# A change to a kernel

A Trainium2 kernel in Tile. Each change is traced through the code before it is run; then its result is given, and at the end why.

## The inputs

From the reference program:

~~~python
D_MODEL = 1024
BATCH = 1
SEQ = 256
DEPTH = 2
N_MIXERS = 2
N_POOL_LAYERS = (DEPTH + 1) // 2
N_DN_LAYERS = DEPTH // 2
RMS_EPS = 1e-6
POOL_WINDOWS = (2, 4, 8, 16)
POOL_GROUPS = len(POOL_WINDOWS)
POOL_GROUP_DIM = D_MODEL // POOL_GROUPS
DN_HEAD_DIM = 128
DN_HEADS = D_MODEL // DN_HEAD_DIM
DN_KEY_DIM = DN_HEADS * DN_HEAD_DIM
DN_CONV = 4
DN_CHUNK = 64
DN_IN_DIM = 4 * DN_KEY_DIM + 2 * DN_HEADS
DENSE_FF = 2816
N_EXPERTS = 8
TOP_K = 2
EXPERT_FF = 3584
DEPTH_2 = 1
MEM_LEN = 256
HD = 64
SB_HEADS = 8
FOX_HEADS = 8
MEM_HEADS = 4
MEM_HD = 128
D_SB = SB_HEADS * HD
D_FOX = FOX_HEADS * HD
D_MEM = MEM_HEADS * MEM_HD
N_BRANCH = 3
D_FF = 4 * D_MODEL
BLOCK_Q = 128
EPS = 1e-6
NEG_INF = -1e30
SPLITS = (D_SB, D_SB, D_SB, D_FOX, D_FOX, D_FOX, FOX_HEADS, D_MEM, N_BRANCH * D_MODEL)
D_IN = sum(SPLITS)
_drawn_inputs = setup_inputs
def setup_inputs(seed=0):
    out = dict(first_inputs(seed))
    for name, value in second_inputs(seed + 1).items():
        if name != "x":
            out[name + "_2"] = value
    return out
def setup_inputs(seed=0):
    import zlib
    import numpy as np
    out = dict(_drawn_inputs(seed))
    spreads = {}
    factors = {'g_mix_norm_2': 5.423,
     'g_mem_norm_2': 8.0,
     'g_fox_q_2': 8.0,
     'g_fox_k_2': 8.0,
     'g_mem_q_2': 8.0,
     'g_mem_k_2': 8.0,
     'g_mlp_norm_2': 9.36}
    for name, (base, spread) in spreads.items():
        noise = np.random.default_rng([zlib.crc32(name.encode()), seed]).standard_normal(out[name].shape)
        drawn = base * np.exp(spread * noise) if base else spread * noise
        out[name] = __import__('jax').numpy.asarray(drawn.astype(out[name].dtype))
    for name, factor in factors.items():
        out[name] = (out[name] * factor).astype(out[name].dtype)
    return out
~~~

## The kernel

This version passes the check below. Parts that the changes do not touch are left out, as marked.

~~~python
import math
from contextlib import ExitStack, contextmanager, nullcontext
import numpy as np
import concourse.bass as bass
import concourse.tile as tile
from concourse import mybir
# ... lines 7 to 12 stand in the diff
AX = mybir.AxisListType
PSUM = bass.MemoryType.PSUM
D = 1024
NT = 256
KD = D // 128
FF0 = 2816
FF1 = 4096
NE = 8
FE = 3584
FC = 896
RAW_D = 3072
RAW_M = 4608
FIRST_M = (1792, 1792)
SPARE_1 = []
# ... lines 27 to 33 stand in the diff
OFF_SBQ, OFF_SBK, OFF_SBV = 0, 512, 1024
OFF_FQ, OFF_FK, OFF_FV = 1536, 2048, 2560
OFF_FL, OFF_MQ, OFF_GT = 3072, 3080, 3592
def tblk(name, c0, k=KD, w=128):
    return (name, "t", c0, k, w)
def nrow(name, r0, c0, w, k=1):
    return (name, "n", r0, c0, w, k)
# ... lines 41 to 48 left out
def plan_first():
    u = [nrow("pool_w_in", k, 0, D) for k in range(KD)]
# ... lines 51 to 53 left out
    u += [tblk("dn_w_in", 4096, KD, 16)]
    for c0 in (0, 512):
        u += [nrow("w_mem_kv_2", k, c0, 512, 2) for k in range(0, KD, 2)]
# ... lines 57 to 62 left out
    u += [nrow("dn_w_out", k, 0, D) for k in range(KD)]
    return u
def plan_moe():
    u = []
    n = NE * 4
    for i in range(n + 1):
        if i < n:
            e, c = divmod(i, 4)
            for w in ("moe_w_gate", "moe_w_up"):
                u += [(w, "e", e, k, c * FC, FC) for k in range(KD)]
        if i:
            e, c = divmod(i - 1, 4)
            u += [("moe_w_down", "e", e, c * 7 + k, 0, D) for k in range(7)]
    return u
def plan_second():
    w = "w_in_2"
    u = [tblk(w, OFF_FL, KD, 8)]
    def nat(c0):
        return [nrow(w, j, c0, 512, 2) for j in range(0, KD, 2)]
# ... lines 82 to 95 left out
    u += [nrow("w_out_2", k, 0, D) for k in range(KD)]
# ... lines 97 to 108 left out
def pack_tiles(units, cap, first=()):
    tiles, cur, n = [], [], 0
    for u in units:
        c = unit_cols(u)
        if n + c > (first[len(tiles)] if len(tiles) < len(first) else cap):
            tiles.append((cur, n))
            cur, n = [], 0
        cur.append(u)
        n += c
    tiles.append((cur, n))
    return tiles
def lay_unit(inp, u):
    w = inp[u[0]][0]
    kind = u[1]
    if kind == "t":
        _, _, c0, k, n = u
        return w[:k * 128, c0:c0 + n].reshape(k, 128, n).transpose(1, 0, 2).reshape(128, k * n)
    if kind == "n":
        _, _, r0, c0, n, k = u
# ... lines 128 to 130 left out
    _, _, e, r, c0, n = u
    return w[e, r * 128:(r + 1) * 128, c0:c0 + n]
def lay_stream(inp, units, cap, first=()):
    tiles = pack_tiles(units, cap, first)
# ... lines 135 to 172 left out
def band_const():
# ... lines 174 to 176 left out
    for g, w in enumerate((2, 4, 8, 16)):
        cnt = np.minimum(t + 1, w)
        for sc in range(2):
            d = t - (s + sc * 128)
            out[:, g, sc] = ((d >= 0) & (d < w)) * 1.0 - (d == 0) * cnt
    return out.reshape(128, 2048)
def small_cols(inp):
# ... lines 184 to 192 left out
    parts["rw"] = inp["moe_router_w"][0].reshape(KD, 128, NE).transpose(1, 0, 2).reshape(128, KD * NE)
# ... lines 194 to 198 left out
def lay_inputs(inputs):
# ... lines 200 to 204 left out
    return {
# ... lines 206 to 208 left out
        "small": np.ascontiguousarray(np.concatenate([sm[n] for n, _ in SMALL_COLS], axis=1)),
        "cst": np.concatenate([v for v in const_cols().values()], axis=1),
# ... lines 211 to 216 left out
def cs(c):
    return slice(c * 128, (c + 1) * 128)
class Stream:
    def __init__(self, kb, units, src, cap, wsp, first=(), spare=()):
        self.kb, self.src, self.cap, self.wsp = kb, src, cap, wsp
        self.raw = None
        self.tiles = pack_tiles(units, cap, first)
        self.units = units
        self.where = []
        for i, (us, n) in enumerate(self.tiles):
            c = 0
            for u in us:
                self.where.append((i, c))
                c += unit_cols(u)
        self.offs = [0]
        for _, n in self.tiles:
            self.offs.append(self.offs[-1] + n)
# ... lines 234 to 237 left out
    def load(self, pieces=1):
# ... lines 239 to 242 left out
        r = self.raw.tile([128, self.cap], F32, name="raw")
        step = n // pieces
        for c in range(0, n, step):
            ap = bass.AP(tensor=self.src.tensor, offset=self.src.offset + self.offs[i] * 128 + c,
                         ap=[[n, 128], [1, step]])
            self.kb.nc.sync.dma_start(r[:, c:c + step], ap)
        self.loaded[i] = r
        self.next_load += 1
    def nxt(self, expect=None):
        nc = self.kb.nc
        u = self.units[self.i]
        assert expect is None or u[0] == expect, (u, expect)
        t, c = self.where[self.i]
        self.i += 1
        while self.next_load <= t:
            self.load()
        n = unit_cols(u)
        raw = self.loaded[t][:, c:c + n]
        hi = self.wsp.tile([128, 1024], F32R, name="whi")
        lo = self.wsp.tile([128, 1024], F32R, name="wlo")
        eng = nc.gpsimd if self.i in self.spare else nc.vector
        with self.kb.held():
            nc.scalar.copy(hi[:, :n], raw)
            eng.tensor_tensor(lo[:, :n], raw, hi[:, :n].bitcast(F32), op=OP.subtract)
        return hi, lo
class KB:
# ... lines 269 to 276 stand in the diff
    def setup(self, wsp):
        nc, I = self.nc, self.I
        enter, pool = self.ctx.enter_context, self.pool
        self.cp = enter(pool("consts"))
        self.hp = enter(pool("hres"))
        self.gp = enter(pool("gp"))
        self.sp = enter(pool("small", 2))
# ... lines 284 to 293 left out
        self.C = {}
# ... lines 295 to 298 left out
        m = sum(w for _, w in SMALL_COLS)
        st = self.cp.tile([128, m], F32, name="smallc")
# ... lines 301 to 304 left out
        self.st = Stream(self, plan_first(), I["w_first"], RAW_D, self.wsp, spare=SPARE_1)
# ... lines 306 to 315 left out
    def row(self, i):
        g = self.gp.tile([128, D], F32, name="grow", bufs=2)
# ... lines 318 to 320 left out
    def mm3(self, out, l, r, first, last):
        mm = self.nc.tensor.matmul
        mm(out, l[0], r[0], start=first, stop=False)
        mm(out, l[0], r[1], start=False, stop=False)
        mm(out, l[1], r[0], start=False, stop=last)
    def split_ps(self, hi, lo, ps):
        self.last_hi = self.nc.scalar.copy(hi, ps)
# ... lines 328 to 339 stand in the diff
    def held(self):
        if self.pins[2] <= 0:
            yield
            return
        self.pins[2] -= 1
        with self.tc.issue_after(self.pins[0].ins), self.tc.issue_after(self.pins[1].ins):
            yield
    @contextmanager
    def behind(self):
        with self.tc.issue_after(self.last_hi.ins), self.tc.issue_after(self.last_lo.ins):
            yield
    def guess(self, y, x):
        self.nc.vector.tensor_scalar(y.bitcast(I32), x.bitcast(I32), -0.5, float(0x5F3759DF), op0=OP.mult, op1=OP.add)
    def rsqrt(self, x, pool, cols, name="rq"):
        V = self.nc.vector
# ... lines 355 to 357 left out
        for _ in range(3):
            V.tensor_tensor(t, y, y, op=OP.mult)
            V.scalar_tensor_tensor(t, t, -0.5, x, op0=OP.mult, op1=OP.mult)
            V.scalar_tensor_tensor(y, t, 1.5, y, op0=OP.add, op1=OP.mult)
        return y
    def rsqrt1(self, x, name):
        V, pool = self.nc.vector, self.sp
        m = pool.tile([128, 1], F32, name=name + "m")
        t = pool.tile([128, 1], F32, name=name + "t")
        y = pool.tile([128, 1], F32, name=name)
        self.guess(y, x)
        V.tensor_scalar(m, x, -0.5, None, op0=OP.mult)
        for _ in range(3):
            V.scalar_tensor_tensor(t, y, m, y, op0=OP.mult, op1=OP.mult)
# ... lines 372 to 388 stand in the diff
        r = r or self.r
        xn = dst or pool.tile([128, 2, D], F32, name=name)
        hi = (tpool or pool).tile([128, KD, NT], F32R, name=tname + "h")
        lo = (tpool or pool).tile([128, KD, NT], F32R, name=tname + "l")
        for c in range(2):
          with self.soon((P0, P1)[c]):
            for q in range(2):
# ... lines 396 to 403 stand in the diff
                self.split_ps(hi[:, 4 * q:4 * q + 4, c * 128:(c + 1) * 128],
                              lo[:, 4 * q:4 * q + 4, c * 128:(c + 1) * 128], p)
        return xn, (hi, lo)
    def lin_t(self, st, xT, out, name, k=KD):
        w = st.nxt(name)
        for j in range(k):
            self.mm3(out, (w[0][:, j * 128:(j + 1) * 128], w[1][:, j * 128:(j + 1) * 128]),
                     (xT[0][:, j], xT[1][:, j]), j == 0, j == k - 1)
    def rows_acc(self, ws, xs, acc, first, last):
        for c in range(2):
            for i, (w, x) in enumerate(zip(ws, xs)):
                for n in range(2):
                    self.mm3(acc[c][n], (x[0][:, c * 128:(c + 1) * 128], x[1][:, c * 128:(c + 1) * 128]),
                             (w[0][:, n * 512:(n + 1) * 512], w[1][:, n * 512:(n + 1) * 512]),
                             first and i == 0, last and i == len(ws) - 1)
    def small_n(self, st, xT, name, n, pool, ps, tag="pt"):
        nc = self.nc
        w = st.nxt(name)
        p = ps.tile([128, NT], F32, name=tag)
        for k in range(KD):
            ks = slice(k * n, (k + 1) * n)
            self.mm3(p[:n], (w[0][:, ks], w[1][:, ks]), (xT[0][:, k], xT[1][:, k]), k == 0, k == KD - 1)
        t = pool.tile([n, NT], F32, name="sm%d" % n)
        nc.scalar.copy(t, p[:n])
        p = ps.tile([128, 2, n], F32, name=tag)
        for c in range(2):
            nc.tensor.transpose(p[:, c], t[:, cs(c)], self.C["ident"][:n, :n])
        return p
    def lin_n(self, st, xT, acc, name, k=KD, group=4):
        for j in range(0, k, group):
            ws = [st.nxt(name) for _ in range(group)]
            xs = [(xT[0][:, j + i], xT[1][:, j + i]) for i in range(group)]
            self.rows_acc(ws, xs, acc, j == 0, j + group == k)
# ... lines 437 to 449 stand in the diff
        with self.pool("pl", 1) as pl, self.pool("plps", 4, space=PSUM) as ps, \
                self.pool("placc", 1, space=PSUM) as pa:
            xn, xT = self.norm_t(self.h, self.g0, pl, ps)
            acc = self.acc_tiles(pa)
            self.lin_n(st, xT, acc, "pool_w_in")
            self.rest()
# ... lines 456 to 458 left out
            nc.scalar.copy(bandr, band)
            uh = pl.tile([128, 2, D], F32R, name="uh")
            ul = pl.tile([128, 2, D], F32R, name="ul")
            for c in range(2):
                for n in range(2):
                    s = slice(n * 512, (n + 1) * 512)
                    self.split_ps(uh[:, c, s], ul[:, c, s], acc[c][n])
            mh = pl.tile([128, KD, NT], F32R, name="mh", tag="xTh")
            ml = pl.tile([128, KD, NT], F32R, name="ml", tag="xTl")
            for b in range(0, KD, 2):
                p = ps.tile([128, 2, NT], F32, name="pt")
                for r in range(2):
                    ch = slice((b + r) * 128, (b + r + 1) * 128)
                    gi = b // 2
                    for i, (u, s) in enumerate(((uh, 0), (ul, 0), (uh, 1), (ul, 1))):
# ... lines 474 to 477 left out
            wg = [st.nxt("pool_w_group") for _ in range(4)]
            for c in range(2):
                for q in range(2):
                    p = ps.tile([128, 2, NT], F32, name="pt")
                    for r in range(2):
                        gi = 2 * q + r
                        for k in range(2):
                            self.mm3(p[:, r], (mh[:, 2 * gi + k, c * 128:(c + 1) * 128],
# ... lines 486 to 493 left out
                    hs = self.h[:, c, q * 512:(q + 1) * 512]
                    nc.vector.tensor_tensor(hs, y.rearrange("p a b -> p (a b)"), hs, op=OP.add)
                self.hsum(self.h, c)
    def ffn(self, st, row, pairs, up, down, gate=None, last=False, at=-1, extra=None):
        nc, tc = self.nc, self.tc
        with self.pool("ff", 1) as pl, self.pool("ffps", 4, space=PSUM) as ps, \
                self.pool("ffacc", 1, space=PSUM) as pa:
            sq = self.last_sq
            _, xT = self.norm_t(self.h, self.row(row), pl, ps)
            if gate:
                self.hold(sq, self.last_xn, 2)
            acc = self.acc_tiles(pa)
            prev = None
            def block(name):
                p = ps.tile([128, 2, NT], F32, name="pt")
                for r in range(2):
                    self.lin_t(st, xT, p[:, r], name)
                return p
            for i in range(pairs + 1):
                cur = None
                if i == at:
                    with self.behind():
                        extra(ps)
                if i < pairs:
                    t = pl.tile([128, 2, NT], F32, name="hid", bufs=2)
                    if gate:
                        pg = block(gate)
                        nc.scalar.activation(t, pg, AF.Silu)
# ... lines 522 to 531 left out
                if prev:
                    ws = [st.nxt(down) for _ in range(2)]
                    self.rows_acc(ws, [(prev[0][:, r], prev[1][:, r]) for r in range(2)], acc, i == 1, i == pairs)
# ... lines 535 to 539 left out
            for c in range(2):
                for n in range(2):
                    sl = slice(n * 512, (n + 1) * 512)
                    nc.vector.tensor_tensor(self.h[:, c, sl], acc[c][n], self.h[:, c, sl], op=OP.add)
                    (nc.sync, nc.scalar)[n].dma_start(o[:, c, sl], self.h[:, c, sl])
    def deltanet(self, st):
        tc = self.tc
        with self.pool("dn", 1) as pl, self.pool("dnps", 2, space=PSUM) as pa, \
                self.pool("dnpm", 1, space=PSUM) as pm:
            with self.pool("dnx", 1) as px:
                _, xT = self.norm_t(self.h, self.row(2), px, pa, tpool=pl)
# ... lines 551 to 556 left out
        nc, C = self.nc, self.C
        mm = nc.tensor.matmul
        V = nc.vector
# ... lines 560 to 565 left out
        nc.scalar.activation(e, e, AF.Exp, scale=-1.0)
        V.tensor_scalar(e, e, 1.0, None, op0=OP.add)
# ... lines 568 to 584 left out
        V.tensor_tensor(ekd, p, gc, op=OP.subtract)
        nc.scalar.activation(ekd, ekd, AF.Exp)
        return beta, gd, gc, ngc, egc, ekd
    def dn_core(self, st, xT, dec, pl, wk, pa, pm):
        nc, C = self.nc, self.C
        mm = nc.tensor.matmul
        V = nc.vector
        beta, gd, gc, ngc, egc, ekd = dec
        def proj(part, hp):
            ps = pa.tile([128, 2, NT], F32, name="pt")
# ... lines 595 to 664 left out
        for hp in range(4):
            o, z = outs[hp]
            p = pa.tile([128, 4, 128], F32, name="pt")
# ... lines 668 to 672 left out
            ws = [st.nxt("dn_w_out") for _ in range(2)]
# ... lines 674 to 677 left out
        nc, V = self.nc, self.nc.vector
# ... lines 679 to 682 left out
        nc.scalar.activation(e, e, AF.Exp, scale=-1.0)
        V.tensor_scalar(u, e, 1.0, None, op0=OP.add)
        V.tensor_scalar(d, u, -1.0, None, op0=OP.add)
        V.tensor_tensor(d, e, d, op=OP.subtract)
        nc.scalar.activation(e, u, AF.Ln)
        V.reciprocal(u, u)
        V.tensor_tensor(d, d, u, op=OP.mult)
        V.tensor_tensor(e, e, d, op=OP.add)
        V.scalar_tensor_tensor(out, x, 0.0, e, op0=OP.max, op1=OP.add)
    def dn_solve(self, hp, qT, kT, wk, pm, beta, dt):
        nc, C = self.nc, self.C
        mm, V = nc.tensor.matmul, nc.vector
# ... lines 695 to 699 left out
        for i, (r, c) in enumerate(CH):
            mm(p[:, i], kT[:, r, cs(c)], kT[:, r, cs(c)], start=True, stop=True)
        N = wk.tile([128, 4, 128], F32, name="nmat", bufs=2)
        for i, (r, c) in enumerate(CH):
# ... lines 704 to 706 left out
        for i, (r, c) in enumerate(CH):
            mm(p[:, i], kT[:, r, cs(c)], qT[:, r, cs(c)], start=True, stop=True)
        QK = wk.tile([128, 4, 128], F32, name="qkd", bufs=4)
        V.tensor_tensor(QK, p, dt, op=OP.mult)
# ... lines 711 to 714 left out
        for s, Q in self.lev.items():
# ... lines 716 to 722 left out
            nc.scalar.copy(packed(T), even(p))
# ... lines 724 to 730 left out
            r = slice(0, Q.shape[2])
# ... lines 732 to 735 left out
    def dn_out(self, hp, prep, vT, wk, pm, beta, egc):
        nc, C = self.nc, self.C
        mm, V = nc.tensor.matmul, nc.vector
# ... lines 739 to 742 left out
        for i, (r, c) in enumerate(CH):
            nc.tensor.transpose(p[:, i], vT[:, r, cs(c)], C["ident"])
        v = wk.tile([128, 4, 128], F32, name="vnat", bufs=1)
        nc.scalar.copy(v, p)
# ... lines 747 to 750 left out
        for r in range(2):
            h = 2 * hp + r
            nc.scalar.activation(vn[:, 2 * r], p[:, r], AF.Copy, scale=beta[:, 0, h:h + 1])
# ... lines 754 to 757 left out
        nc.scalar.copy(S, p[:, :2])
        p = bank()
        for r in range(2):
            mm(p[:, r], kT[:, r, cs(1)], S[:, r], start=True, stop=True)
        for r in range(2):
            mm(p[:, 2 + r], qT[:, r, cs(1)], S[:, r], start=True, stop=True)
        qs = wk.tile([128, 4, 128], F32, name="qstate", tag="nmat", bufs=2)
        for r in range(2):
            h = 2 * hp + r
            nc.scalar.activation(qs[:, r], p[:, r], AF.Copy, scale=egc[:, 1, h:h + 1])
            nc.scalar.activation(qs[:, 2 + r], p[:, 2 + r], AF.Copy, scale=egc[:, 1, h:h + 1])
# ... lines 769 to 772 left out
        for r in range(2):
            h = 2 * hp + r
            nc.scalar.activation(vn[:, 2 * r + 1], p[:, r], AF.Copy, scale=beta[:, 1, h:h + 1])
# ... lines 776 to 779 left out
        for r in range(2):
            nc.scalar.copy(o[:, 2 * r], p[:, 2 * r])
            V.tensor_tensor(o[:, 2 * r + 1], p[:, 2 * r + 1], qs[:, 2 + r], op=OP.add)
        s = wk.tile([128, 4], F32, name="oss")
        for i in range(4):
            j = wk.tile([128, 128], F32, name="ojunk")
            nc.scalar.activation(j, o[:, i], AF.Square, accum_out=s[:, i:i + 1])
        V.tensor_scalar(s, s, 1.0 / 128, EPS, op0=OP.mult, op1=OP.add)
        rs = self.rsqrt(s, wk, 4, "l2r")
        V.tensor_tensor(o, o, rs[:, :, None].to_broadcast([128, 4, 128]), op=OP.mult)
        return o
    def route(self, pl, rp, ps):
        nc, tc, C, V = self.nc, self.tc, self.C, self.nc.vector
# ... lines 793 to 812 stand in the diff
            V.scalar_tensor_tensor(lg[:, c], p, self.r[c], C["rb"], op0=OP.mult, op1=OP.add)
            V.tensor_scalar(self.hn[:, c], hg[:, c], self.r[c], None, op0=OP.mult)
        rank = rp.tile([128, 2, NE], F32, name="rank")
        gt = rp.tile([128, 2, NE, NE], F32, name="gt")
        eq = rp.tile([128, 2, NE, NE], F32, name="eq")
        lb = lg[:, :, None, :].to_broadcast([128, 2, NE, NE])
        l1 = lg[:, :, :, None].to_broadcast([128, 2, NE, NE])
        V.tensor_tensor(gt, lb, l1, op=OP.is_gt)
        V.tensor_tensor(eq, lb, l1, op=OP.is_equal)
        V.tensor_tensor(eq, eq, C["lt8"].rearrange("p (a b) -> p a b", a=NE)[:, None].to_broadcast([128, 2, NE, NE]),
                        op=OP.mult)
# ... lines 824 to 851 stand in the diff
        m = self.I["mem"].rearrange("(c p) d -> p c d", p=128)
        r = {}
        for c in range(2):
            nc.sync.dma_start(mem[:, c], m[:, c])
            self.hsum(mem, c, r=r)
        _, self.mT = self.norm_t(mem, self.row(6), rp, ps, dst=mem, tname="mT", r=r)
        self.rp = rp
    def memory(self, st, pa, pm):
        nc, C = self.nc, self.C
        acc = [pm.tile([128, 512], F32, name="pn", bufs=2) for _ in range(2)]
        self.heads(self.nat512(st, self.mT, "w_mem_kv_2", acc), 4, C["mkg"], self.mk, self.rp, pa)
# ... lines 863 to 875 stand in the diff
            for j in range(4):
                for c in range(2):
                    mm(p[:, j], self.hn[:, c, (4 * q + j) * 128:(4 * q + j + 1) * 128], oh[:, c],
                       start=c == 0, stop=c == 1)
            self.split_ps(xg[0][:, 4 * q:4 * q + 4], xg[1][:, 4 * q:4 * q + 4], p)
        p = pt.tile([128, 260], F32, name="pt")
        for c in range(2):
            nc.tensor.transpose(p[:, c * 128:(c + 1) * 128], oh[:, c], C["ident"])
        for c in range(2):
            mm(p[:, 256:257], oh[:, c], self.gates[:, c, e:e + 1], start=c == 0, stop=c == 1)
        oht = wk.tile([128, 2, 128], F32R, name="oht")
        nc.scalar.copy(oht, p[:, :256].rearrange("p (c t) -> p c t", c=2))
# ... lines 888 to 901 stand in the diff
        def half(name, xg, k, w, p, last):
            for s in range(2):
                self.mm3(p[s][:, :448], (xg[0][:, k], xg[1][:, k]),
                         (w[0][:, s * 448:(s + 1) * 448], w[1][:, s * 448:(s + 1) * 448]), k == 0, k == KD - 1)
        for i in range(n + 1):
            cur = None
            if i < n:
# ... lines 909 to 911 left out
                for part, name in enumerate(("moe_w_gate", "moe_w_up")):
                    p = [pg.tile([128, 512], F32, name="gu") for _ in range(2)]
                    for k in range(KD):
                        half(name, xg, k, st.nxt(name), p, False)
                    for s in range(2):
                        hs = hid[:, s * 448:(s + 1) * 448]
                        if part == 0:
                            nc.scalar.activation(hs, p[s][:, :448], AF.Silu)
                        else:
                            V.tensor_tensor(hs, p[s][:, :448], hs, op=OP.mult)
                hT = (wk.tile([128, 7, 128], F32R, name="hTh"), wk.tile([128, 7, 128], F32R, name="hTl"))
                for j0, j1 in ((0, 4), (4, 7)):
                    p = pt.tile([128, 4, 128], F32, name="pt")
                    for j in range(j0, j1):
                        nc.tensor.transpose(p[:, j - j0], hid[:, j * 128:(j + 1) * 128], C["ident"])
                    self.split_ps(hT[0][:, j0:j1], hT[1][:, j0:j1], p[:, :j1 - j0])
                cur = (e, c, hT)
                if c == 1 and e + 1 < NE:
                    lists[e + 1] = self.gather(e + 1, wk, pt)
            if prev:
# ... lines 932 to 949 stand in the diff
                            p = pt.tile([128, 512], F32, name="pt")
# ... lines 951 to 986 stand in the diff
                V.tensor_scalar(self.h[:, c], hg[:, c], self.rsqrt1(r1[c], "r%d" % c), None, op0=OP.mult)
        return xT
    def pair_t(self, st, xT, name, pa, k=KD):
        p = pa.tile([128, 2, NT], F32, name="pt")
        for r in range(2):
            self.lin_t(st, xT, p[:, r], name, k)
        return p
    def nat512(self, st, xT, name, acc):
        for k in range(0, KD, 2):
            w = st.nxt(name)
            for c in range(2):
                cs = slice(c * 128, (c + 1) * 128)
                for r in range(2):
                    self.mm3(acc[c], (xT[0][:, k + r, cs], xT[1][:, k + r, cs]),
                             (w[0][:, r * 512:(r + 1) * 512], w[1][:, r * 512:(r + 1) * 512]),
                             k + r == 0, k + r == KD - 1)
        return acc
    def heads(self, ps2, n, gain, out, wk, ps, tag="pt", bufs=None):
        nc, V = self.nc, self.nc.vector
        w = 512 // n
        for c in range(2):
            sq = wk.tile([128, 512], F32, name="hsq", tag="e2")
            nc.scalar.activation(sq, ps2[c], AF.Square)
            s = wk.tile([128, n], F32, name="hs%d" % n)
            V.tensor_reduce(s, sq.rearrange("p (h d) -> p h d", h=n), axis=AX.X, op=OP.add)
            V.tensor_scalar(s, s, 1.0 / w, EPS, op0=OP.mult, op1=OP.add)
            r = self.rsqrt(s, wk, n, "hr%d" % n)
            V.tensor_tensor(sq.rearrange("p (h d) -> p h d", h=n), ps2[c].rearrange("p (h d) -> p h d", h=n),
                            r[:, :, None].to_broadcast([128, n, w]), op=OP.mult)
            p = ps.tile([128, 4, 128], F32, name=tag, bufs=bufs)
            for j in range(4):
                nc.tensor.transpose(p[:, j], sq[:, j * 128:(j + 1) * 128], self.C["ident"])
            nc.scalar.activation(out[:, :, cs(c)], p, AF.Copy, scale=gain)
    def mix(self, st, xT, pl, wk, pa, pm):
        nc, C, V = self.nc, self.C, self.nc.vector
        mm = nc.tensor.matmul
        mk, mv = self.mk, self.mv
        p = self.small_n(st, xT, "w_in_2", 8, pl, pm, tag="po")
        fl = pl.tile([128, 2, 8], F32, name="fl")
        V.tensor_tensor(fl, p, C["bf"][:, None, :].to_broadcast([128, 2, 8]), op=OP.add)
# ... lines 1027 to 1032 left out
        mm(p[:, 1], C["ones"], lf[:, 0], start=False, stop=True)
        nF = pl.tile([128, 2, 8], F32, name="nF")
        nc.scalar.copy(nF, p)
        def nat(t):
            for c, p in enumerate(self.nat512(st, xT, "w_in_2",
                                              [pa.tile([128, 512], F32, name="pt") for _ in range(2)])):
                nc.scalar.copy(t[:, c], p)
# ... lines 1040 to 1042 left out
        raw = pl.tile([128, 2, 2, 512], F32, name="fqk", tag="merged")
        def branch(i, o, name):
            for b in range(0, KD, 2):
                p = self.pair_t(st, xT, "w_in_2", pa)
                t = wk.tile([128, 2, NT], F32, name="gate")
                ins = nc.scalar.activation(t, p, AF.Sigmoid)
                with self.tc.issue_after(ins.ins):
                    nc.scalar.preload_act_table_set(LN_EXP)
                p = self.pair_t(st, o, name, pa, 4)
                m = merged[:, b:b + 2]
                V.tensor_tensor(t if i else m, p, t, op=OP.mult)
                if i:
                    V.tensor_tensor(m, m, t, op=OP.add)
# ... lines 1056 to 1059 left out
        for b in range(4):
            p = self.pair_t(st, xT, "w_in_2", pa)
            nc.scalar.activation(q[:, b], p[:, 0], AF.Copy, scale=0.125)
            nc.scalar.copy(k[:, b], p[:, 1])
# ... lines 1064 to 1077 left out
        self.heads(nat(pl.tile([128, 2, 512], F32, name="mqn", tag="v2", bufs=2)), 4, C["mqg"], mq, wk, pm, tag="pr", bufs=2)
# ... lines 1079 to 1081 left out
        merged = pl.tile([128, KD, NT], F32, name="merged")
# ... lines 1083 to 1087 left out
        for g in range(2):
# ... lines 1089 to 1091 left out
            ws = [st.nxt("w_out_2") for _ in range(4)]
# ... lines 1093 to 1096 left out
    def stick(self, hb, q, k, v, o, wk, pm):
        nc, C, V = self.nc, self.C, self.nc.vector
        mm = nc.tensor.matmul
        po = pm.tile([128, NT], F32, name="po")
        for r in range(2):
# ... lines 1102 to 1111 left out
            sp = wk.tile([128, 384], F32, name="sbs", tag="s2")
            V.scalar_tensor_tensor(sp, z, 0.0, e, op0=OP.max, op1=OP.add)
            d = sp.rearrange("p (a t) -> p a t", a=3)[:, 0:3:2]
            V.tensor_tensor(d, d, C["tris"][:, None, :].to_broadcast([128, 2, 128]), op=OP.mult)
# ... lines 1116 to 1127 left out
    def fox(self, hb, q, k, v, lf, nF, o, wk, pm):
        nc, C, V = self.nc, self.C, self.nc.vector
        mm = nc.tensor.matmul
        po = pm.tile([128, NT], F32, name="po")
        for r in range(2):
# ... lines 1133 to 1161 left out
            pt = wk.tile([128, 384], F32, name="fxp", tag="s2")
# ... lines 1163 to 1166 left out
    def mematt(self, hh, mq, mk, mv, o, wk, pm):
        nc, C, V = self.nc, self.C, self.nc.vector
        mm = nc.tensor.matmul
# ... lines 1170 to 1175 left out
        V.tensor_reduce(m, pz, axis=AX.X, op=OP.max)
# ... lines 1177 to 1187 left out
        pt = wk.tile([128, 2, NT], F32, name="mmp", tag="s2")
        nc.scalar.copy(pt, pT)
        po = pm.tile([128, NT], F32, name="po")
        for s in range(2):
            mm(po, mv[:, s, hh * 128:(hh + 1) * 128], pt[:, s], start=s == 0, stop=s == 1)
        self.put_o(o, hh, po, wk)
    def rare(self, pg, pt, pd):
        t = self.stm.where[self.stm.i][0]
        while self.stm.next_load < min(t + 4, len(self.stm.tiles)):
            self.stm.load()
        most = self.nc.values_load(self.cnti[0:1, 0:1], min_val=0, max_val=NT)
        with self.tc.If(most > 128):
            self.overflow(pg, pt, pd)
    def overflow(self, pg, pt, pd):
        nc, C, V = self.nc, self.C, self.nc.vector
        mm = nc.tensor.matmul
        sm = self.stm
        index = {u: i for i, u in enumerate(sm.units)}
# ... lines 1206 to 1212 left out
        misc, xg, hid, hT, y = [self.wsp.tile([128, 1024], F32, name="wlo") for _ in range(5)]
        pos = misc[:, 0:2 * NE].rearrange("p (c e) -> p c e", c=2)
        oh = misc[:, 128:384].rearrange("p (c t) -> p c t", c=2)
        oht = misc[:, 512:769]
        V.tensor_scalar(pos, self.pos[:, 0:2], -128.0, None, op0=OP.add)
        for e in range(NE):
            for c in range(2):
                V.tensor_scalar(oh[:, c], C["iota"], pos[:, c, e:e + 1], self.sel[:, c, e:e + 1],
                                op0=OP.is_equal, op1=OP.mult)
            for q in range(2):
                p = pt.tile([128, 512], F32, name="pt")
                for j in range(4):
                    for c in range(2):
                        mm(p[:, j * 128:(j + 1) * 128], self.hn[:, c, (4 * q + j) * 128:(4 * q + j + 1) * 128],
                           oh[:, c], start=c == 0, stop=c == 1)
                nc.scalar.copy(xg[:, q * 512:(q + 1) * 512], p)
            p = pt.tile([128, 260], F32, name="pt")
            for c in range(2):
                nc.tensor.transpose(p[:, c * 128:(c + 1) * 128], oh[:, c], C["ident"])
            for c in range(2):
                mm(p[:, 256:257], oh[:, c], self.gates[:, c, e:e + 1], start=c == 0, stop=c == 1)
            nc.scalar.copy(oht, p[:, :257])
            acc = [pd.tile([128, 512], F32, name="dacc") for _ in range(2)]
            for c in range(4):
                for part, name in enumerate(("moe_w_gate", "moe_w_up")):
                    p = [pg.tile([128, 512], F32, name="gu") for _ in range(2)]
                    for k in range(KD):
                        w = unit((name, "e", e, k, c * FC, FC))
                        for s in range(2):
                            mm(p[s][:, :448], xg[:, k * 128:(k + 1) * 128], w[:, s * 448:(s + 1) * 448],
                               start=k == 0, stop=k == KD - 1)
                    for s in range(2):
                        hs = hid[:, s * 448:(s + 1) * 448]
                        if part == 0:
                            nc.scalar.activation(hs, p[s][:, :448], AF.Silu)
                        else:
                            V.tensor_tensor(hs, p[s][:, :448], hs, op=OP.mult)
                for j0, j1 in ((0, 4), (4, 7)):
                    p = pt.tile([128, 512], F32, name="pt")
# ... lines 1252 to 1254 left out
                    nc.scalar.copy(hT[:, j0 * 128:j1 * 128], p[:, :(j1 - j0) * 128])
                for k in range(7):
                    w = unit(("moe_w_down", "e", e, c * 7 + k, 0, D))
                    for s in range(2):
                        mm(acc[s], hT[:, k * 128:(k + 1) * 128], w[:, s * 512:(s + 1) * 512],
                           start=c == 0 and k == 0, stop=c == 3 and k == 6)
            for s in range(2):
                ys = y[:, s * 512:(s + 1) * 512]
                nc.scalar.activation(ys, acc[s], AF.Copy, scale=oht[:, 256:257])
                for t in range(2):
                    p = pt.tile([128, 512], F32, name="pt")
                    mm(p, oht[:, t * 128:(t + 1) * 128], ys, start=True, stop=True)
                    hs = self.h[:, t, s * 512:(s + 1) * 512]
                    V.tensor_tensor(hs, p, hs, op=OP.add)
@with_exitstack
def build(ctx, tc, I, out):
    kb = KB(ctx, tc, I, out)
    kb.setup(5)
    raws = ExitStack()
    kb.st.raw = raws.enter_context(kb.pool("rawa", 3, side="right"))
    kb.start()
    kb.pool_layer(kb.st)
    with kb.pool("mkv") as mkp:
        kb.mk = mkp.tile([128, 4, NT], F32, name="mk")
        kb.mv = mkp.tile([128, 2, 512], F32, name="mv")
        kb.mems = ExitStack()
        rp = kb.mems.enter_context(kb.pool("mem", side="right"))
        kb.ffn(kb.st, 1, 11, "ffn_w_up", "ffn_w_down", gate="ffn_w_gate", at=6,
               extra=lambda ps: kb.mem_norm(rp, ps))
        kb.deltanet(kb.st)
        with kb.pool("moe") as pl:
            with kb.pool("rt") as rp, kb.pool("rtps", 4, space=PSUM) as ps:
                kb.route(pl, rp, ps)
# ... lines 1288 to 1295 stand in the diff
    raws.close()
_OUT = (1, NT, D)
def kernel(**inputs):
    import concourse.bacc as _bacc
    from concourse.bass_utils import run_bass_kernel_spmd as _run
    nc = _bacc.Bacc("TRN2", target_bir_lowering=False, num_devices=1)
# ... lines 1302 to 1310 left out
~~~

## The check

Each version is built for the chip and then run in the instruction-level simulator with its race detector on. The run must end, and the outputs must be finite and agree with the reference within bounds. A version can fail by a data race, a semaphore race, a deadlock, NaN or inf, wrong values, a read of memory that it has not written, or a refusal by the build. The simulator fills memory that was never written with NaN and refuses most reads of bytes that still belong to an earlier tile. Tile gives a tile its slot at its first write; tiles of one tag take their slots in the order in which the code first writes them, while other ready work may be reordered; a deadlock over slots is found when the kernel is built.

## Change 1, to the kernel above

~~~diff
--- before.py
+++ after.py
@@ -7,6 +7,7 @@
 from concourse._compat import with_exitstack
 F32 = mybir.dt.float32
 F32R = mybir.dt.float32r
+BF16 = mybir.dt.bfloat16
 I32 = mybir.dt.int32
 AF = mybir.ActivationFunctionType
 OP = mybir.AluOpType
@@ -27,7 +28,6 @@
 SPARE_2 = list(range(2, 6)) + list(range(85, 91))
 LN_EXP = "natural_log_exp_and_others"
 EPS = 1e-6
-RQ = 1
 P0, P1, A0, A1 = 1000, 1000, 1000, 1000
 NEG = -1.0e30
 HD = 64
@@ -269,8 +269,7 @@
     def __init__(self, ctx, tc, I, out):
         self.ctx, self.tc, self.I, self.out = ctx, tc, I, out
         self.nc = tc.nc
-        self.r = {}
-        self.late = None
+        self.r, self.sts, self.sqs = {}, {}, {}
         self.pins = [None, None, 0]
     def pool(self, name, bufs=1, **kw):
         return self.tc.tile_pool(name=name, bufs=bufs, reuse_waits="tile", **kw)
@@ -328,12 +327,11 @@
         self.last_lo = self.nc.vector.tensor_tensor(lo, ps, hi.bitcast(F32), op=OP.subtract)
     def hold(self, act, dve, units):
         self.pins = [act, dve, units]
-    def first(self, ins):
-        if self.late is not None:
-            self.tc.add_manual_dep(self.late.ins, ins.ins.name,
+    def first(self, ins, others):
+        for o in others:
+            self.tc.add_manual_dep(o.ins, ins.ins.name,
                                    mybir.DependencyInfo(mybir.DependencyClass.NoSync, mybir.DependencyReason.DATA),
-                                   reason="the first chunk's norm comes first")
-            self.late = None
+                                   reason="order of the chain")
     def soon(self, n):
         return self.tc.high_priority(offset=n) if n else nullcontext()
     @contextmanager
@@ -372,17 +370,18 @@
             V.scalar_tensor_tensor(y, t, 1.5, y, op0=OP.add, op1=OP.mult)
         return y
     def sumsq(self, x, c, name="ss"):
-        nc = self.nc
         s = self.sp.tile([128, 2], F32, name=name)
         for i in range(2):
-            j = self.gp.tile([128, 512], F32, name="junk")
-            self.last_sq = nc.scalar.activation(j, x[:, c, i * 512:(i + 1) * 512], AF.Square, scale=1.0 / 32,
-                                                accum_out=s[:, i:i + 1])
+            self.sqs[c, i] = self.square(x[:, c, i * 512:(i + 1) * 512], s[:, i:i + 1])
         return s
+    def square(self, x, out):
+        j = self.gp.tile([128, 512], F32, name="junk")
+        self.last_sq = self.nc.scalar.activation(j, x, AF.Square, scale=1.0 / 32, accum_out=out)
+        return self.last_sq
     def hsum(self, x, c, r=None):
         s = self.sumsq(x, c)
         t = self.sp.tile([128, 1], F32, name="st")
-        self.nc.vector.scalar_tensor_tensor(t, s[:, 0:1], EPS, s[:, 1:2], op0=OP.add, op1=OP.add)
+        self.sts[c] = self.nc.vector.scalar_tensor_tensor(t, s[:, 0:1], EPS, s[:, 1:2], op0=OP.add, op1=OP.add)
         (self.r if r is None else r)[c] = self.rsqrt1(t, "r%d" % c)
     def norm_t(self, h, g, pool, ps, dst=None, name="xn", tname="xT", tag="pt", r=None, tpool=None):
         nc = self.nc
@@ -396,8 +395,6 @@
                 sl = slice(q * 512, (q + 1) * 512)
                 self.last_xn = nc.vector.scalar_tensor_tensor(xn[:, c, sl], h[:, c, sl], r[c], g[:, sl],
                                                               op0=OP.mult, op1=OP.mult)
-                if c == 0 and q == 1:
-                    self.first(self.last_xn)
                 p = ps.tile([128, 4, 128], F32, name=tag)
                 for j in range(4):
                     nc.tensor.transpose(p[:, j], xn[:, c, (4 * q + j) * 128:(4 * q + j + 1) * 128], self.C["ident"])
@@ -437,13 +434,14 @@
     def acc_tiles(self, ps):
         return [[ps.tile([128, 512], F32, name="acc%d%d" % (c, n)) for n in range(2)] for c in range(2)]
     def add_acc(self, acc):
+        self.late = []
         for c in range(2):
             with self.soon((A0, A1)[c]):
                 for n in range(2):
                     s = self.h[:, c, n * 512:(n + 1) * 512]
                     ins = self.nc.vector.tensor_tensor(s, acc[c][n], s, op=OP.add)
-                    if n == 0:
-                        self.late = ins if c else None
+                    if c:
+                        self.late.append(ins)
                 self.hsum(self.h, c)
     def pool_layer(self, st):
         nc, tc, I = self.nc, self.tc, self.I
@@ -793,20 +791,30 @@
         st = self.st
         mm = nc.tensor.matmul
         g = self.row(3)
+        trisb = rp.tile([128, 128], BF16, name="trisb")
+        onesb = rp.tile([128, 128], BF16, name="onesb")
+        nc.gpsimd.tensor_copy(trisb, C["tris"])
+        nc.gpsimd.tensor_copy(onesb, C["ones"])
+        hT = rp.tile([128, KD, NT], F32, name="hgT")
         hg = rp.tile([128, 2, D], F32, name="hg")
-        hT = rp.tile([128, KD, NT], F32, name="hgT")
         self.hn = pl.tile([128, 2, D], F32, name="hn")
-        lg = rp.tile([128, 2, NE], F32, name="lg")
+        lg = pl.tile([128, 2, NE], F32, name="lg")
         for c in range(2):
             for q in range(2):
                 sl = slice(q * 512, (q + 1) * 512)
                 ins = V.tensor_tensor(hg[:, c, sl], self.h[:, c, sl], g[:, sl], op=OP.mult)
-                if q == RQ:
-                    self.first(ins)
+                if c == 0 and q == 1:
+                    self.first(ins, self.late + [self.sts[0]])
                 p = ps.tile([128, 4, 128], F32, name="pt")
                 for j in range(4):
                     nc.tensor.transpose(p[:, j], hg[:, c, (4 * q + j) * 128:(4 * q + j + 1) * 128], C["ident"])
-                nc.scalar.copy(hT[:, 4 * q:4 * q + 4, cs(c)], p)
+                copied = nc.scalar.copy(hT[:, 4 * q:4 * q + 4, cs(c)], p)
+            if c == 0:
+                self.first(copied, [self.sqs[1, 0], self.sqs[1, 1]])
+            else:
+                with tc.issue_after(copied.ins):
+                    nc.scalar.preload_act_table_set(LN_EXP)
+                self.hold(copied, ins, 5)
             p = ps.tile([128, NE], F32, name="pt")
             for k in range(KD):
                 mm(p, hT[:, k, cs(c)], C["rw"][:, k * NE:(k + 1) * NE], start=k == 0, stop=k == KD - 1)
@@ -824,28 +832,30 @@
         V.tensor_tensor(gt, gt, eq, op=OP.add)
         V.tensor_reduce(rank, gt, axis=AX.X, op=OP.add)
         self.sel = pl.tile([128, 2, NE], F32, name="sel")
+        selb = rp.tile([128, 2, NE], BF16, name="selb")
+        V.tensor_scalar(selb, rank, 2.0, None, op0=OP.is_lt)
+        p = ps.tile([128, 3, NE], F32, name="pt")
+        mm(p[:, 0], trisb, selb[:, 0], start=True, stop=True)
+        mm(p[:, 1], trisb, selb[:, 1], start=True, stop=False)
+        mm(p[:, 1], onesb, selb[:, 0], start=False, stop=True)
+        mm(p[:, 2], onesb, selb[:, 0], start=True, stop=False)
+        mm(p[:, 2], onesb, selb[:, 1], start=False, stop=True)
+        self.pos = pl.tile([128, 3, NE], F32, name="pos")
+        V.tensor_copy(self.pos, p)
         V.tensor_scalar(self.sel, rank, 2.0, None, op0=OP.is_lt)
         m = rp.tile([128, 2], F32, name="mx")
         V.tensor_reduce(m, lg, axis=AX.X, op=OP.max)
         V.tensor_tensor(lg, lg, m[:, :, None].to_broadcast([128, 2, NE]), op=OP.subtract)
         nc.scalar.activation(lg, lg, AF.Exp)
+        self.gates = pl.tile([128, 2, NE], F32, name="gates")
+        self.weigh = lg, pl.tile([128, 2], F32, name="sg")
+    def gate(self):
+        V = self.nc.vector
+        lg, m = self.weigh
         V.tensor_tensor(lg, lg, self.sel, op=OP.mult)
         V.tensor_reduce(m, lg, axis=AX.X, op=OP.add)
         V.reciprocal(m, m)
-        self.gates = pl.tile([128, 2, NE], F32, name="gates")
         V.tensor_tensor(self.gates, lg, m[:, :, None].to_broadcast([128, 2, NE]), op=OP.mult)
-        p = ps.tile([128, 3, NE], F32, name="pt")
-        mm(p[:, 0], C["tris"], self.sel[:, 0], start=True, stop=True)
-        mm(p[:, 1], C["tris"], self.sel[:, 1], start=True, stop=False)
-        mm(p[:, 1], C["ones"], self.sel[:, 0], start=False, stop=True)
-        mm(p[:, 2], C["ones"], self.sel[:, 0], start=True, stop=False)
-        mm(p[:, 2], C["ones"], self.sel[:, 1], start=False, stop=True)
-        self.pos = pl.tile([128, 3, NE], F32, name="pos")
-        nc.scalar.copy(self.pos, p)
-        cnt = pl.tile([128, 1], F32, name="cntf")
-        V.tensor_reduce(cnt, self.pos[:, 2], axis=AX.X, op=OP.max)
-        self.cnti = pl.tile([128, 1], I32, name="cnti")
-        V.tensor_copy(self.cnti, cnt)
     def mem_norm(self, rp, ps):
         nc = self.nc
         mem = rp.tile([128, 2, D], F32, name="mem")
@@ -863,13 +873,16 @@
         acc = [pm.tile([128, 512], F32, name="pm%d" % i) for i in range(2)]
         for c, p in enumerate(self.nat512(st, self.mT, "w_mem_kv_2", acc)):
             nc.scalar.copy(self.mv[:, c], p)
-    def gather(self, e, wk, pt, base=0.0):
+    def gather(self, e, wk, pt):
         nc, C, V = self.nc, self.C, self.nc.vector
         mm = nc.tensor.matmul
         oh = wk.tile([128, 2, 128], F32, name="oh")
         for c in range(2):
-            V.tensor_scalar(oh[:, c], C["iota"], self.pos[:, c, e:e + 1], self.sel[:, c, e:e + 1],
-                            op0=OP.is_equal, op1=OP.mult)
+            ins = V.tensor_scalar(oh[:, c], C["iota"], self.pos[:, c, e:e + 1], self.sel[:, c, e:e + 1],
+                                  op0=OP.is_equal, op1=OP.mult)
+        if e == 0:
+            with self.tc.issue_after(ins.ins):
+                self.gate()
         xg = (wk.tile([128, KD, 128], F32R, name="xgh"), wk.tile([128, KD, 128], F32R, name="xgl"))
         for q in range(2):
             p = pt.tile([128, 4, 128], F32, name="pt")
@@ -888,14 +901,21 @@
         gs = wk.tile([128, 1], F32, name="gslot")
         nc.scalar.copy(gs, p[:, 256:257])
         return xg, oht, gs
-    def experts(self, pl):
-        with self.pool("mow", 2) as wk, self.pool("mogu", 4, space=PSUM) as pg, \
-                self.pool("most", 2, space=PSUM) as pt, self.pool("mody", 2, space=PSUM) as pd:
-            self.expert_loop(wk, pg, pt, pd)
+    def experts(self, raws):
+        with self.pool("mogu", 4, space=PSUM) as pg, self.pool("most", 2, space=PSUM) as pt, \
+                self.pool("mody", 2, space=PSUM) as pd:
+            with self.pool("mow", 2) as wk:
+                self.expert_loop(wk, pg, pt, pd)
+            raws.close()
     def expert_loop(self, wk, pg, pt, pd):
         nc, C, V = self.nc, self.C, self.nc.vector
         st = self.stm
         lists = {0: self.gather(0, wk, pt)}
+        cnt = wk.tile([128, 1], F32, name="cntf", bufs=1)
+        self.cnti = wk.tile([128, 1], I32, name="cnti", bufs=1)
+        with self.behind():
+            V.tensor_reduce(cnt, self.pos[:, 2], axis=AX.X, op=OP.max)
+            V.tensor_copy(self.cnti, cnt)
         accs = {}
         prev = None
         n = NE * 4
@@ -932,18 +952,22 @@
                 e, c, hT = prev
                 if c == 0:
                     accs[e] = [pd.tile([128, 512], F32, name="dacc") for _ in range(2)]
-                for k in range(7):
-                    w = st.nxt("moe_w_down")
+                k = 0
+                while k < 7:
+                    m = 4 if e == NE - 1 and c == 3 and k == 3 else 1
+                    ws = [st.nxt("moe_w_down") for _ in range(m)]
                     for s in range(2):
-                        self.mm3(accs[e][s], (hT[0][:, k], hT[1][:, k]),
-                                 (w[0][:, s * 512:(s + 1) * 512], w[1][:, s * 512:(s + 1) * 512]),
-                                 c == 0 and k == 0, c == 3 and k == 6)
+                        for j, w in enumerate(ws):
+                            self.mm3(accs[e][s], (hT[0][:, k + j], hT[1][:, k + j]),
+                                     (w[0][:, s * 512:(s + 1) * 512], w[1][:, s * 512:(s + 1) * 512]),
+                                     c == 0 and k == 0, c == 3 and k + j == 6)
+                    k += m
                 if c == 3:
                     _, oht, gs = lists.pop(e)
                     acc = accs.pop(e)
                     for s in range(2):
-                        yh = wk.tile([128, 512], F32R, name="yh", bufs=1)
-                        yl = wk.tile([128, 512], F32R, name="yl", bufs=1)
+                        yh = wk.tile([128, 512], F32R, name="yh")
+                        yl = wk.tile([128, 512], F32R, name="yl")
                         nc.scalar.activation(yh, acc[s], AF.Copy, scale=gs)
                         V.scalar_tensor_tensor(yl, acc[s], gs, yh.bitcast(F32), op0=OP.mult, op1=OP.subtract)
                         for t in range(2):
@@ -951,36 +975,43 @@
                             nc.tensor.matmul(p, oht[:, t], yh, start=True, stop=False)
                             nc.tensor.matmul(p, oht[:, t], yl, start=False, stop=True)
                             hs = self.h[:, t, s * 512:(s + 1) * 512]
-                            V.tensor_tensor(hs, p, hs, op=OP.add)
+                            self.late = [V.tensor_tensor(hs, p, hs, op=OP.add)]
                     if e == 4:
                         self.rare(pg, pt, pd)
             prev = cur
     def block2(self, st):
         nc, V = self.nc, self.nc.vector
-        with self.pool("b2", 1) as pl, self.pool("b2ps", 3, space=PSUM) as pa, \
-                self.pool("b2pm", 1, space=PSUM) as pm:
-            with self.pool("b2x", 1) as px:
+        with self.pool("b2", 1) as pl, ExitStack() as first:
+            px = first.enter_context(self.pool("b2x", 1))
+            with self.pool("b2ps", 3, space=PSUM) as pa, self.pool("b2pm", 1, space=PSUM) as pm:
                 xT = self.entry(px, pl, pa)
-            with self.pool("b2w", 2) as wk:
-                self.mix(st, xT, pl, wk, pa, pm)
+                first.close()
+                with self.pool("b2w", 2) as wk:
+                    self.mix(st, xT, pl, wk, pa, pm)
     def entry(self, px, pl, ps):
         nc, V = self.nc, self.nc.vector
         hg = px.tile([128, 2, D], F32, name="hg")
         r1, r2 = {}, {}
-        for c in range(2):
-            for q in range(2):
-                sl = slice(q * 512, (q + 1) * 512)
-                V.tensor_tensor(hg[:, c, sl], self.h[:, c, sl], self.gf[:, sl], op=OP.mult)
-            s1 = self.sumsq(self.h, c)
+        ss = [[self.sp.tile([128, 2], F32, name=n) for n in ("ss", "ss2")] for _ in range(2)]
+        for q in range(2):
+            sl = slice(q * 512, (q + 1) * 512)
+            for c in range(2):
+                self.square(self.h[:, c, sl], ss[c][0][:, q:q + 1])
+                ins = V.tensor_tensor(hg[:, c, sl], self.h[:, c, sl], self.gf[:, sl], op=OP.mult)
+                if q == 1 and c == 0:
+                    self.first(ins, self.late)
+                sq = self.square(hg[:, c, sl], ss[c][1][:, q:q + 1])
+        for c in range(2):
+            s1, s2 = ss[c]
             t1 = self.sp.tile([128, 1], F32, name="st")
             V.scalar_tensor_tensor(t1, s1[:, 0:1], EPS, s1[:, 1:2], op0=OP.add, op1=OP.add)
-            s2 = self.sumsq(hg, c, "ss2")
             t2 = self.sp.tile([128, 1], F32, name="st2")
             V.scalar_tensor_tensor(t2, t1, EPS, s2[:, 0:1], op0=OP.mult, op1=OP.add)
             V.tensor_tensor(t2, t2, s2[:, 1:2], op=OP.add)
             r2[c] = self.rsqrt1(t2, "rr%d" % c)
             r1[c] = t1
         _, xT = self.norm_t(hg, self.gm, px, ps, r=r2, tpool=pl)
+        self.hold(sq, self.last_xn, 5)
         with self.behind():
             nc.scalar.preload_act_table_set(LN_EXP)
             for c in range(2):
@@ -1288,8 +1319,7 @@
             kb.gf, kb.gm = kb.row(4), kb.row(7)
             raws.close()
             kb.stm.raw = raws.enter_context(kb.pool("rawm", 4, side="right"))
-            kb.experts(pl)
-            raws.close()
+            kb.experts(raws)
         kb.st2.raw = raws.enter_context(kb.pool("rawb", 3, side="right"))
         kb.block2(kb.st2)
     kb.ffn(kb.st2, 8, 16, "w_ff_up_2", "w_ff_down_2", last=True)
~~~

### Trace

1. The diff, hunk by hunk.
 - Header: `BF16` is added and `RQ` is removed.
 - `KB.__init__`: `self.late` goes; dicts `sts` and `sqs` come.
 - `first` takes a list and adds NoSync edges.
 - `sumsq` is split into `square`; `hsum` records `sts[c]`.
 - `norm_t` loses its `first` call.
 - `add_acc` collects both c=1 adds in `self.late`.
 - `route`: bf16 `trisb`, `onesb`, `selb`; `lg` moves from `rp` to `pl`; ordering edges, a table preload and a `hold` of 5 units are added; the count matmuls come earlier; gate arithmetic moves to `gate()`.
 - `gather`: drops `base` and calls `gate()` for e=0.
 - `experts`: takes `raws` and closes it after `mow`. `cntf`/`cnti` move to `mow`.
 - `expert_loop`: the last four down units are grouped; `yh`/`yl` get two slots; `self.late` is set.
 - `block2`: `b2x` is closed through an `ExitStack`. `entry`: loops are reordered.
 - `build`: calls `experts(raws)`.

2. Names. Could `self.late` be read before it exists? Its first reader is `self.first(ins, self.late + [self.sts[0]])` in `route`; the old `route` already used the value left by `add_acc`. The one reader in `entry` follows `self.late = [V.tensor_tensor(hs, p, hs, op=OP.add)]`. `sts` and `sqs` start as dicts, and `hsum` fills `sts[c]` and, through `sumsq`, `sqs[c, 0]` and `sqs[c, 1]`. `last_sq`, which `ffn` reads, is still assigned in `square`. `RQ` has no other printed reader.

3. Ordering edges: can one point backward and close a cycle? In `route`, c=0 q=1: the multiply (VectorE) comes after the adds in `late` and after `sts[0]`, all VectorE and traced earlier. `copied` at c=0 (ScalarE) comes after squares `sqs[1,0]` and `sqs[1,1]`, ScalarE and traced earlier. In `entry` the multiply at q=1, c=0 comes after the last expert's add into `h[:, 1, 512:1024]`, VectorE and earlier. Each edge joins one engine to itself and runs forward in trace order. NoSync edges carry no wait, but the data dependencies of `h`, `hg` and `hT` are still tracked by Tile, so these edges only choose an order.

4. `hold(copied, ins, 5)` at c=1: `copied` is the q=1 ScalarE copy, `ins` the q=1 VectorE multiply. The next `nxt` calls are those of `stm` in the expert loop, traced later. Their copies sit behind work that needs no weight slot. In `entry`, `hold(sq, self.last_xn, 5)` pins the first units of `mix` behind the last square and last norm multiply; neither needs a `whi` or `wlo` slot. No slot circle forms.

5. The bf16 counts. `nc.gpsimd.tensor_copy(trisb, C["tris"])` is SBUF to SBUF, so the rule that GpSimd cannot touch PSUM is kept. The mask, the ones and `selb` (0 or 1 from `is_lt`) are representable exactly in bf16. Sums reach at most 256 and accumulate in fp32 PSUM. Both matmul operands are bf16. Is this a low-precision accumulation? No reduction writes bf16; `selb` is an elementwise compare.

6. PSUM flags in that tile of `[128, 3, 8]`, one bank. Column group 0 is one matmul with start and stop. Group 1 starts, clears the bank's bits, overwrites its columns, then the second matmul adds with its bits set. Group 2 starts only after group 1 has ended. The Trainium skill's PSUM page says a `first_mm` clears bits over the bank but not data, so groups 0 and 1 keep their finished sums. `V.tensor_copy(self.pos, p)` has one PSUM input and writes SBUF, which is legal.

7. Gates. Who writes `gates` before the matmul `mm(p[:, 256:257], oh[:, c], self.gates[:, c, e:e + 1], ...)` of `gather(0)`? `gate()` is traced directly after the two `oh` writes, ahead of that matmul. Its inputs are `lg` (Exp in place by ScalarE) and `sel`. Does `lg` outlive `rt`? It now comes from `pl`, pool `moe`, open through the experts. `sg` and `gates` come from `pl` too. `mx` stays in `rp` and is read only inside `route`. Rank comparisons read `lg` before the subtraction overwrites it, in trace order. The product, sum and reciprocal keep the old arithmetic.

8. `cnti` is now in `mow` with `bufs=1`, under its own tag. It is written after `gather(0)` behind `last_lo`, and read by `values_load` in `rare` at e=4, while `mow` is open. `overflow` reads `self.pos`, `self.sel` and `self.gates`, all in `pl`.

9. The down loop by hand. For e=0, c=0: m=1, k=0..6; start only at k=0. For e=7, c=3: k=0,1,2 singly, then k=3 gives m=4, j=0..3 covering 3..6, and k becomes 7. `stop` falls at k+j=6 for each s. Units consumed: 3+4=7, as before. Four pairs of `whi`/`wlo` are live at once and `kb.setup(5)` gives five slots. The two `dacc` banks are separate, so finishing s=0 before s=1 disturbs nothing.

10. Space: `yh` and `yl` grow by one slot each, 2 x 512 x 4 = 4096 bytes per partition. The larger printed items are `rawm` 4 x 18432 = 73728, weights 10 x 4096 = 40960, `h` 8192, `gp` 10240, `mkv` 8192, `hn` 8192 and `mow`. `mow` is 2 x (1024 + 8192 + 3584 + 7168 + 1024 + 4096) = 50176 plus small tiles. The sum is 199680 bytes against about 208 KiB (212992). The constants' widths and the close of the `mem` pool are in omitted lines, so the total cannot be formed.

11. Pool lifetimes. `raws.close()` now follows the exit of `mow`, while three PSUM pools remain open. SBUF right side and PSUM are different spaces, and the last `stm.nxt` has been traced by then. In `block2`, `first.close()` ends `b2x` after `entry` and before `b2w` opens, so the left-hand SBUF order stays last in, first out. Does `xT` live in `b2x`? No: `norm_t(..., tpool=pl)` puts it in `b2`. `hg` is read last by the `h` rescale inside `entry`.

12. `entry` arithmetic. `ss` and `ss2` have two tiles each in `sp` with two slots. Each column q is written in pass q, and both columns exist before `t1` and `t2` read them. `square(hg...)` follows its `hg` multiply. `t1` occupies two `st` slots and both stay live to `rsqrt1(r1[c], ...)`; no third `st` tile is made. `junk` is one slot rewritten eight times on ScalarE, with tracked order.

13. The table preload sits after `copied`; later functions are Copy and Exp, then Silu. The skill states that a load is put before every activation needing one, so a wrong table is not left active.

14. Weighing: no printed line yields a race, an unwritten read, a cycle or a changed sum. The riskiest new access is `gates` and `lg` read after `rt` closes, closed by `lg = pl.tile([128, 2, NE], F32, name="lg")` and by `self.gate()` preceding the matmul. The residue is the 4 KiB growth, which would show as a build refusal. The forecast is a pass.

Verdict before the run: it passes the check (chance of passing: 83 in 100).

### Result

The version passed the check.

## Why change 1 passed

A near version deadlocked:

~~~text
DeadlockException: Deadlock detected!
Tile grow_5214 (needed by I-5215, InstDMACopy from kernel.py::318) is waiting for a slot of tag 'grow' (without tag= or offset=, a tile's tag is its name) of pool 'gp' (bufs=2); all of that tag's slots are held by grow_5123, grow_5212.
Tile raw_5431 (needed by I-5432, InstDMACopy from kernel.py::248) is waiting for a slot of tag 'raw' (without tag= or offset=, a tile's tag is its name) of pool 'rawm' (bufs=4); all of that tag's slots are held by raw_5279, raw_5301, raw_5323, raw_5379.
If the tiles on a line above must be live at the same time, raise bufs= for their tag or give some of them another tag.
[cut]
~~~

From that version to this one (the hunks that bear on the fault; 3 others are left out):

~~~diff
--- before.py
+++ after.py
@@ -974,5 +976,5 @@
                             nc.tensor.matmul(p, oht[:, t], yl, start=False, stop=True)
                             hs = self.h[:, t, s * 512:(s + 1) * 512]
-                            V.tensor_tensor(hs, p, hs, op=OP.add)
+                            self.late = [V.tensor_tensor(hs, p, hs, op=OP.add)]
                     if e == 4:
                         self.rare(pg, pt, pd)
~~~

The risky place is `self.first(ins, self.late)` in `entry`. `add_manual_dep(o.ins, ins.ins.name, ...)` makes each `o` wait for `ins`: the removed reason says "the first chunk's norm comes first", and the deadlock fits only that direction. Every instruction in `late` must therefore be one that `ins` does not itself need.

The line that keeps this is `self.late = [V.tensor_tensor(hs, p, hs, op=OP.add)]`. After the loop it holds only the last add, into `h[:, 1, 512:1024]`. The multiply at q=1, c=0 reads `h[:, 0, 512:1024]`, so that add can wait for it without a circle.

Without the line, `late` still held the c=1 adds from `add_acc`. Those waited for a multiply in `entry`, behind all the experts, while `route`'s c=1 multiplies and the experts needed the `h[:, 1]` they write. That is a true cycle.

The message fits. Likely `grow_5123` is `route`'s `row(3)`, still unread for c=1, and `grow_5212` and `grow_5214` are `row(4)` and `row(7)`. The four `raw` tiles of `rawm` are full because the experts cannot start. The slots are symptoms, so raising `bufs` would not break this cycle (not run). The pool reshuffling does not touch it.

On a chip. No chip run of this version is shown, and a pass in the simulator leaves that open.

The trace in hindsight. The forecast was right, but by a wrong cause at the decisive place. Step 3 has the direction wrong: "the multiply (VectorE) comes after the adds in `late` and after `sts[0]`"; those wait for the multiply. Likewise `copied` precedes `sqs[1, 0]` and `sqs[1, 1]`, and the multiply in `entry` precedes the last expert add. So "Each edge joins one engine to itself and runs forward in trace order" is false too: each stays on one engine but points from a later traced instruction to an earlier one. Step 2 quoted the protecting line, but only for existence. Step 14's riskiest access, `gates` and `lg`, is not it. The result settles step 10's space doubt for the build; that step rested on left-out lines.

To carry over. When a change adds manual order edges, establish which end waits, then check that the list passed was refreshed since its last use and that the instruction it must wait for depends on none of its members.
